# A change to a kernel

A Trainium2 kernel in Tile. Each change is traced through the code before it is run; then its result is given, and at the end why.

## The inputs

From the reference program:

~~~python
D_MODEL = 2048
BATCH = 1
SEQ = 256
DEPTH = 1
LRU_WIDTH = D_MODEL
LRU_HEADS = 16
LRU_HEAD_DIM = LRU_WIDTH // LRU_HEADS
CONV_W = 4
LRU_C = 8.0
HEAD_DIM = 128
N_Q_HEADS = 16
N_KV_HEADS = 4
GQA_GROUP = N_Q_HEADS // N_KV_HEADS
WINDOW = 128
ATTN_WIDTH = N_Q_HEADS * HEAD_DIM
KV_WIDTH = N_KV_HEADS * HEAD_DIM
N_BRANCHES = 2
C_IN = 2 * LRU_WIDTH + ATTN_WIDTH + 2 * KV_WIDTH + N_BRANCHES * D_MODEL
SPLITS = tuple(np.cumsum([LRU_WIDTH, LRU_WIDTH, ATTN_WIDTH, KV_WIDTH, KV_WIDTH]).tolist())
FFN_HIDDEN = int(math.ceil(8 * D_MODEL / 3 / 256) * 256)
N_MOD = 6
EPS = 1e-6
kernel_name = "hybrid_rglru_swa_sink_adaln_block"
_drawn_inputs = setup_inputs
def setup_inputs(seed: int = 0) -> dict:
    key = jax.random.key(seed)
    ks = jax.random.split(key, 24)
    f32 = jnp.float32
    def nrm(k, shape, scale):
        return jax.random.normal(k, shape, f32) * scale
    a0 = jax.random.uniform(ks[11], (DEPTH, LRU_WIDTH), f32, 0.9, 0.999)
    p0 = a0 ** (1.0 / LRU_C)
    lru_lambda = jnp.log(p0) - jnp.log1p(-p0)
    return {
        "x": nrm(ks[0], (BATCH, SEQ, D_MODEL), 1.0),
        "c": nrm(ks[1], (BATCH, D_MODEL), 1.0),
        "ada_w": nrm(ks[2], (DEPTH, D_MODEL, N_MOD * D_MODEL), D_MODEL ** -0.5),
        "ada_b": nrm(ks[3], (DEPTH, N_MOD * D_MODEL), 0.01),
        "norm1_g": 1.0 + nrm(ks[4], (DEPTH, D_MODEL), 0.02),
        "w_in": nrm(ks[5], (DEPTH, D_MODEL, C_IN), D_MODEL ** -0.5),
        "b_in": nrm(ks[6], (DEPTH, C_IN), 0.01),
        "conv_w": nrm(ks[7], (DEPTH, CONV_W, LRU_WIDTH), CONV_W ** -0.5),
        "conv_b": nrm(ks[8], (DEPTH, LRU_WIDTH), 0.01),
        "lru_wa": nrm(ks[9], (DEPTH, LRU_HEADS, LRU_HEAD_DIM, LRU_HEAD_DIM), LRU_HEAD_DIM ** -0.5),
        "lru_ba": nrm(ks[10], (DEPTH, LRU_WIDTH), 0.01),
        "lru_wx": nrm(ks[12], (DEPTH, LRU_HEADS, LRU_HEAD_DIM, LRU_HEAD_DIM), LRU_HEAD_DIM ** -0.5),
        "lru_bx": nrm(ks[13], (DEPTH, LRU_WIDTH), 0.01),
        "lru_lambda": lru_lambda,
        "sinks": nrm(ks[14], (DEPTH, N_Q_HEADS), 0.5),
        "w_lru_out": nrm(ks[15], (DEPTH, LRU_WIDTH, D_MODEL), LRU_WIDTH ** -0.5),
        "w_attn_out": nrm(ks[16], (DEPTH, ATTN_WIDTH, D_MODEL), ATTN_WIDTH ** -0.5),
        "w_o": nrm(ks[17], (DEPTH, D_MODEL, D_MODEL), D_MODEL ** -0.5),
        "norm2_g": 1.0 + nrm(ks[18], (DEPTH, D_MODEL), 0.02),
        "w_ffn_in": nrm(ks[19], (DEPTH, D_MODEL, 2 * FFN_HIDDEN), D_MODEL ** -0.5),
        "w_ffn_out": nrm(ks[20], (DEPTH, FFN_HIDDEN, D_MODEL), FFN_HIDDEN ** -0.5),
        "final_g": 1.0 + nrm(ks[21], (D_MODEL,), 0.02),
    }
def setup_inputs(seed=0):
    import zlib
    import numpy as np
    out = dict(_drawn_inputs(seed))
    spreads = {}
    factors = {'ada_b': 2.782,
     'norm1_g': 4.259,
     'b_in': 4.816,
     'conv_b': 5.821,
     'lru_ba': 40.35,
     'lru_bx': 27.97,
     'sinks': 7.97,
     'norm2_g': 4.583,
     'final_g': 7.701}
    for name, (base, spread) in spreads.items():
        noise = np.random.default_rng([zlib.crc32(name.encode()), seed]).standard_normal(out[name].shape)
        drawn = base * np.exp(spread * noise) if base else spread * noise
        out[name] = __import__('jax').numpy.asarray(drawn.astype(out[name].dtype))
    for name, factor in factors.items():
        out[name] = (out[name] * factor).astype(out[name].dtype)
    return out
~~~

## The kernel

This version passes the check below. Parts that the changes do not touch are left out, as marked.

~~~python
import math
from contextlib import ExitStack
import concourse.bass as bass
import concourse.tile as tile
from concourse import mybir
from concourse.masks import make_identity
from concourse._compat import with_exitstack
F32 = mybir.dt.float32
F32R = mybir.dt.float32r
AF = mybir.ActivationFunctionType
ALU = mybir.AluOpType
AX = mybir.AxisListType
PSUM = bass.MemoryType.PSUM
P = 128
D = 2048
S = 256
NK = D // P
HID = 5632
NH = HID // P
EPS = 1e-6
NEG = -1.0e30
QK = 128 ** -0.5
CH = 1024
V_C, V_N1, V_N2 = 0, 16, 32
V_BIN = 48
V_CW = V_BIN + 88
V_CB = V_CW + 64
V_BA, V_BX, V_LAM = V_CB + 16, V_CB + 32, V_CB + 48
V_ADA = V_CB + 64
V_SINK = V_ADA + 96
NV = V_SINK + 16
SL_U, SL_LG, SL_Q, SL_K, SL_V, SL_GL, SL_GA = 0, 4, 8, 12, 13, 14, 18
ADA_T = (0, 1, 2, 3, 4)
AHEAD, N_HI, N_LO, N_ADA, N_B4 = 6, 4, 3, 2, 25
N_K = 1
N_WARM = (6, 15, 5)
N_PIECES, N_F, K_FIRST = 3, 4, 2
H_0 = 2.0
H_US = 0.07
AHEAD_T = 2.5
SLACK = (2.0, 2.0)
LATE = 1.0
T_START = (31.0, 33.0)
N_SPARE = 5
T_PE, T_DVE, T_ACT, T_DMA = 2.62 / 1024, 1.13 / 1024, 0.95 / 1024, 1.46 / 1024
@with_exitstack
def hybrid_layer(
    ctx: ExitStack, tc, vecs, x_t, ada_k, ada_t, ada_g, w_in, bv_row, bm_row, bg_row, lru_w, w_lru, w_att, w_o,
    w_f1, w_f2a, w_f2b, w_f2c, fg_row, out,
):
    nc = tc.nc
    ctx.enter_context(tc.manual_schedule())
    const = ctx.enter_context(tc.tile_pool(name="const", bufs=1))
    wp = ctx.enter_context(tc.tile_pool(name="wp", bufs=1))
    hp = ctx.enter_context(tc.tile_pool(name="hp", bufs=1))
    bp = ctx.enter_context(tc.tile_pool(name="bp", bufs=N_B4))
    ap_ = ctx.enter_context(tc.tile_pool(name="ap", bufs=1))
    sp = ctx.enter_context(tc.tile_pool(name="sp", bufs=2))
    ps_w = ctx.enter_context(tc.tile_pool(name="ps_w", bufs=4, space=PSUM))
    ps_m = ctx.enter_context(tc.tile_pool(name="ps_m", bufs=4, space=PSUM))
    dp = ctx.enter_context(tc.tile_pool(name="dp", bufs=1, space=bass.MemoryType.DRAM))
    used = {"b4": 0, "m": 0}
    room = {"b4": N_B4 - 1, "m": 4}
    def free(b4=0, m=0):
        used["b4"] -= b4
        used["m"] -= m
    def b4(name, dt=F32, shape=(4, S)):
        used["b4"] += 1
        return bp.tile([P, *shape], dt, tag="b4", name=name)
    def wtile(name):
        return ps_w.tile([P, 2, S], F32, tag="w", name=name)
    def mtile(name):
        used["m"] += 1
        return ps_m.tile([P, 512], F32, tag="m", name=name)
    def f32(ap):
        return ap.bitcast(F32)
    def rows(t):
        return slice(t * P, (t + 1) * P)
    def early_root():
        nc.scalar.activation(sp.tile([P, 1], F32, tag="st", name="early"), eps_t, AF.Sqrt)
    vec = const.tile([P, NV], F32, name="vec")
    nc.sync.dma_start(vec, vecs)
    def load_x(name):
        ts = []
        for q in range(4):
            t = b4(f"{name}{q}")
            nc.sync.dma_start(t, x_t[:, 4 * q:4 * q + 4, :])
            ts.append(t)
        return ts
    xT = load_x("xT")
    first = [b4(f"ak{i}", F32, (NK // 2, P)) for i in range(2)]
    for i in range(2):
        nc.sync.dma_start(first[i], ada_k[i])
    ones = const.tile([P, P], F32, name="ones")
    nc.vector.memset(ones, 1.0)
    eps_t = const.tile([P, 1], F32, name="eps_t")
    nc.vector.memset(eps_t, EPS)
    ident = const.tile([P, P], F32, name="ident")
    make_identity(nc, ident)
    def keep_warm(n):
        warm = mtile("warm")
        for _ in range(n):
            nc.tensor.matmul(warm[:, 0:P], lhsT=ones, rhs=ones, start=True, stop=True)
        free(m=1)
    keep_warm(N_WARM[0])
    cact = const.tile([P, NK], F32, name="cact")
    nc.scalar.activation(cact, vec[:, V_C:V_C + NK], AF.Silu)
    early_root()
    crow = ap_.tile([P, D], F32, tag="pal", name="crow")
    c_ps = []
    for i in range(4):
        cs = slice(i * 512, (i + 1) * 512)
        nc.vector.tensor_tensor(
            crow[:, cs].rearrange("p (j n) -> p j n", n=P), ident.unsqueeze(1).broadcast_to([P, 4, P]),
            cact[:, 4 * i:4 * i + 4].unsqueeze(2).broadcast_to([P, 4, P]), op=ALU.mult,
        )
        c_ps.append(mtile(f"c_ps{i}"))
        nc.tensor.matmul(c_ps[i], lhsT=ones, rhs=crow[:, cs], start=True, stop=True)
    sqx = [b4(f"sqx{q}") for q in range(4)]
    def squares(q):
        for h in ((slice(0, 4),) if q < 3 else (slice(0, 2), slice(2, 4))):
            nc.scalar.activation(sqx[q][:, h, :], xT[q][:, h, :], AF.Square)
        a = sqx[q]
        for n in (2, 1):
            nc.vector.tensor_tensor(a[:, 0:n, :], a[:, 0:n, :], a[:, n:2 * n, :], op=ALU.add)
        if q in (1, 2):
            nc.vector.tensor_tensor(a[:, 0, :], a[:, 0, :], sqx[q - 1][:, 0, :], op=ALU.add)
    def c_rows(a, b):
        for i in range(a, b):
            nc.vector.tensor_copy(crow[:, i * 512:(i + 1) * 512], c_ps[i])
            free(m=1)
    keep_warm(N_WARM[1])
    c_rows(0, 1)
    squares(0)
# ... lines 135 to 138 left out
    squares(3)
    sc_ps = wtile("sc_ps")[:, 0, 0:P]
    def sum_first(a, b):
        for k in range(a, b):
            nc.tensor.matmul(
                sc_ps, lhsT=cact[:, k:k + 1].broadcast_to([P, P]), rhs=first[k // 8][:, k % 8, :],
                start=k == 0, stop=k == NK - 1,
            )
    clock = {"pe": 0.0, "dve": 0.0, "act": 0.0, "dma": 0.0, "slack": SLACK[0]}
    def charge(dve=0.0, act=0.0):
        clock["dve"] = max(clock["dve"], clock["pe"]) + dve
        clock["act"] = max(clock["act"], clock["pe"]) + act
    def load_time(cols):
        clock["dma"] = max(clock["dma"], clock["pe"]) + cols * T_DMA
        return clock["dma"] + 2
# ... lines 154 to 156 left out
    def run_posts():
        for g in list(posts):
            try:
                charge(*next(g))
            except StopIteration:
                posts.remove(g)
    class Side:
        def __init__(self, gen, most=1):
            self.gen, self.most = gen, most
            self.cost = next(gen)
        def fits(self):
            c = self.cost
            return all(n == 0 or used[k] + n <= room[k] for k, n in zip(("b4", "m"), c[2:4])) and (len(c) < 5 or c[4]())
        def advance(self, force=False):
            if self.cost is None or not (force or self.fits()):
                return False
            charge(*self.cost[:2])
            self.cost = next(self.gen, None)
            return True
        def finish_to(self, there):
            while not there():
                assert self.advance(True)
        def finish(self, meanwhile):
            while self.cost is not None:
                if not self.advance():
                    clock["pe"] += 1
                    meanwhile()
    def run_sides(end):
        for s in sides:
            for _ in range(s.most):
                if s.cost is None:
                    break
                if max(clock["dve"], clock["pe"]) + s.cost[0] > end + clock["slack"]:
                    if s.fits():
                        return
                    break
                if max(clock["act"], clock["pe"]) + s.cost[1] > end + clock["slack"] or not s.advance():
                    break
    items = []
    live = {}
    at = {"load": 0, "hi": 0, "lo": 0}
    def do_load(i):
        src, cols = items[i][0], items[i][1]
        raw = wp.tile([P, CH], F32, tag="raw", name=f"raw{i}", bufs=AHEAD - 1)
        nc.sync.dma_start(raw[:, :cols], src)
        live[i] = [raw, None, None, load_time(cols)]
    def do_hi(i):
        cols, keep = items[i][1], items[i][4]
        if keep:
            hi = b4(f"hi{i}", F32R, (CH,))
        else:
            hi = wp.tile([P, CH], F32R, tag="hi", name=f"hi{i}", bufs=N_HI)
        nc.scalar.copy(hi[:, :cols], live[i][0][:, :cols])
        clock["act"] = max(clock["act"], live[i][3])
        charge(0, cols * T_ACT)
        live[i][1], live[i][3] = hi, clock["act"]
    def do_lo(i):
        cols, keep = items[i][1], items[i][4]
        if keep:
            lo = b4(f"lo{i}", F32R, (CH,))
        else:
            lo = wp.tile([P, CH], F32R, tag="lo", name=f"lo{i}", bufs=N_LO)
        raw, hi = live[i][0], live[i][1]
        nc.vector.tensor_tensor(lo[:, :cols], raw[:, :cols], f32(hi[:, :cols]), op=ALU.subtract)
        clock["dve"] = max(clock["dve"], live[i][3])
        charge(cols * T_DVE, 0)
        live[i][2], live[i][3] = lo, clock["dve"]
        live[i][0] = None
    def upto(what, fn, n):
        while at[what] < min(n, len(items)):
            fn(at[what])
            at[what] += 1
    def step(i):
# ... lines 230 to 242 left out
        if post is not None:
            posts.append(post())
    def in_rows_of(bank):
        return bank.rearrange("p j n -> p (j n)")
    def mm3(ps, l, r, start, stop):
        (lh, ll), (rh, rl) = l, r
        nc.tensor.matmul(ps, lhsT=lh, rhs=rh, start=start, stop=False, skip_group_check=True)
        nc.tensor.matmul(ps, lhsT=lh, rhs=rl, start=False, stop=False, skip_group_check=True)
        nc.tensor.matmul(ps, lhsT=ll, rhs=rh, start=False, stop=stop, skip_group_check=True)
    def add_slab(slab, name, act, k0, k1, post, in_rows=False, before=None, late=0):
        banks = []
        def products(a, b):
            def go(hi, lo):
                if a == k0 + late and before is not None:
                    before()
                if a == k0:
                    banks.extend(wtile(f"{name}_{k0}_{i}") for i in range(2))
                parts = [(kt, f) for kt in range(a, b) for f in range(2 if in_rows else 4)]
                if b == k1:
                    parts.sort(key=lambda p: p[1])
                for kt, f in parts:
                    first, last = kt == k0, kt == k1 - 1
                    ah, al = act(kt)
                    c0 = (kt - a) * 512
                    if in_rows:
                        w = (hi[:, c0:c0 + 512], lo[:, c0:c0 + 512])
                        mm3(banks[f].rearrange("p j n -> p (j n)"), (ah[:, rows(f)], al[:, rows(f)]), w, first, last)
                    else:
                        cs = slice(c0 + f * P, c0 + (f + 1) * P)
                        mm3(banks[f // 2][:, f % 2, :], (hi[:, cs], lo[:, cs]), (ah, al), first and f % 2 == 0, last)
            return go
        for a in range(k0, k1, 2):
            b = min(a + 2, k1)
            items.append((
                slab[:, a * 512:b * 512], (b - a) * 512, products(a, b), (lambda: post(banks)) if b == k1 else None,
                False, 1,
            ))
    modc = const.tile([P, 6, NK], F32, name="modc")
    class Halves:
        def __init__(self, srcs):
            self.srcs, self.got, self.n, self.own = srcs, [], 0, 0
            self.spare, self.limit, self.ahead = lambda: False, len(srcs), AHEAD_T
        def fetch(self):
            while self.n < min(len(self.srcs), self.limit) and clock["dma"] < clock["pe"] + self.ahead:
                if self.own < N_ADA:
                    t = wp.tile([P, CH], F32, tag="araw", name=f"aw{self.n}", bufs=N_ADA)
# ... lines 289 to 298 left out
        def here(self):
            return bool(self.got) and self.got[0][2] < clock["pe"] + LATE
        def take(self):
            t, kind, _ = self.got.pop(0)
            if kind == "own":
                self.own -= 1
            else:
                free(b4=1)
            return t
    cols_done = set()
# ... lines 309 to 329 left out
    h_both = hp.tile([P, NK, 2, S], F32R, tag="h", name="h_both")
    h_hi, h_lo = h_both[:, :, 0, :], h_both[:, :, 1, :]
    def hact(kt):
        while kt not in h_done:
            if not hmod.advance() and not ada.advance():
                clock["pe"] += 1
                halves.fetch()
        return h_hi[:, kt, :], h_lo[:, kt, :]
    normed = set()
    h_done = set()
    def x_norm(kt, n):
        x = xT[kt // 4][:, kt % 4:kt % 4 + n, :]
        nc.vector.tensor_tensor(x, x, rx.unsqueeze(1).broadcast_to([P, n, S]), op=ALU.mult)
        normed.update(range(kt, kt + n))
    hx = {}
    def h_f32(kt):
        tj = hx[kt] = sp.tile([P, S], F32, tag="t2", name=f"hx{kt}")
        nc.scalar.activation(
            tj, xT[kt // 4][:, kt % 4, :], AF.Identity, bias=modc[:, 0, kt:kt + 1], scale=modc[:, 1, kt:kt + 1],
        )
    def h_low(kt):
        nc.vector.tensor_tensor(h_lo[:, kt, :], hx[kt], f32(h_hi[:, kt, :]), op=ALU.subtract)
        h_done.add(kt)
    def modulated():
        for kt in range(2):
# ... lines 355 to 363 left out
        for kt in range(2, NK):
# ... lines 365 to 373 left out
        free(b4=4)
        make_mask()
    START = [s + g for g in range(4) for s in (SL_U, SL_LG)] + [SL_K, SL_V] + list(range(SL_Q, SL_Q + 4))
    ready = set()
    acc, ga = {}, {}
    def start_post(i, s):
        def post(banks):
            if i == 0:
                acc[s] = b4(f"acc{s}")
            a = acc[s]
            if i > 0:
                for b in range(2):
                    a2 = a[:, 2 * b:2 * b + 2, :]
                    nc.vector.tensor_tensor(a2, banks[b], a2, op=ALU.add)
                yield 1.2, 0
            elif s == SL_V:
                for b in range(2):
                    nc.vector.tensor_tensor(
                        a[:, 2 * b:2 * b + 2, :], banks[b], bvb[0].rearrange("p (j n) -> p j n", n=S), op=ALU.add
                    )
                yield 1.2, 0
            else:
                for f in range(4):
                    v = V_BIN + 4 * s + f
                    nc.scalar.activation(a[:, f, :], banks[f // 2][:, f % 2, :], AF.Identity, bias=vec[:, v:v + 1])
                yield 0, 1.6
            if i == 0 and s == SL_V:
                free(b4=1)
            if i == N_PIECES - 1:
                ready.add(s)
        return post
    def piece_ready(i):
        def before():
            if i == N_PIECES - 1:
                sides[:0] = mix
                halves.spare = lambda: False
                clock["slack"] = SLACK[1]
        return before
    bvb = []
    def load_bias():
        bvb.append(b4("bvb", F32, (512,)))
        nc.sync.dma_start(bvb[0], bv_row.partition_broadcast(P))
    class First:
        def __init__(self, slabs):
            self.slabs, self.w, self.banks = slabs, {}, []
        def load(self, kt):
            for n, s in enumerate(self.slabs):
                if n % 2 == 0:
                    t = b4(f"wf{kt}{n}", F32, (2, 512))
                self.w[kt, n] = t[:, n % 2, :]
                nc.sync.dma_start(t[:, n % 2, :], w_in[s][:, kt * 512:(kt + 1) * 512])
# ... lines 425 to 437 left out
        def post(self, n):
            for _ in start_post(0, self.slabs[n])(self.banks[n]):
                pass
            if n > 1:
                free(m=2)
# ... lines 443 to 465 left out
    def ada_rows():
# ... lines 467 to 471 left out
        pa = ap_.tile([P, D], F32, tag="pal", name="pa")
        nc.gpsimd.memset(pa, 0.0)
        nc.sync.dma_start(pa[0:1, :], bg_row)
        for kt in range(NK):
# ... lines 476 to 491 left out
    nsp = const.tile([P, NK], F32, name="nsp")
    psp = const.tile([P, NK], F32, name="psp")
    def decay(_):
        lam = vec[:, V_LAM:V_LAM + NK]
        e_ = sp.tile([P, NK], F32, tag="sm", name="e_")
        z_ = sp.tile([P, NK], F32, tag="sm2", name="z_")
        w_ = sp.tile([P, NK], F32, tag="sm3", name="w_")
# ... lines 499 to 502 left out
        nc.scalar.activation(z_, z_, AF.Exp, scale=-1.0)
# ... lines 504 to 522 left out
    def lru(g):
# ... lines 524 to 541 left out
        waiting = []
        def sigmoids():
            for ps, dst, i, vb in waiting:
                for j in range(2):
                    h = 4 * g + 2 * i + j
                    nc.scalar.activation(dst[:, 2 * i + j, :], ps[:, j, :], AF.Sigmoid, bias=vec[:, vb + h:vb + h + 1])
            waiting.clear()
            free(m=2)
        for i in range(2):
# ... lines 551 to 553 left out
            for w, dst, vb in ((0, r, V_BA), (1, ig, V_BX)):
                ps = mtile(f"lr{g}{w}{i}").rearrange("p (j n) -> p j n", n=S)
                for j in range(2):
# ... lines 557 to 559 left out
                    )
                waiting.append((ps, dst, i, vb))
        free(b4=1)
        yield 0, 1.4
# ... lines 564 to 586 left out
        free(b4=5)
# ... lines 588 to 593 left out
        free(b4=1)
        y_hi[g], y_lo[g] = yh, yl
    masks = []
    def make_mask():
        mask = sp.tile([P, 256], F32, tag="rx", name="mask", bufs=1)
        masks.append(mask)
        nc.vector.memset(mask, 0.0)
        nc.gpsimd.affine_select(
            out=mask[:, 0:P], in_=mask[:, 0:P], compare_op=ALU.is_gt, fill=NEG, base=0,
            pattern=[[1, P]], channel_multiplier=-1,
        )
        nc.gpsimd.affine_select(
            out=mask[:, P:256], in_=mask[:, P:256], compare_op=ALU.is_ge, fill=NEG, base=0,
            pattern=[[-1, P]], channel_multiplier=1,
        )
    at_hi, at_lo = {}, {}
    def attention(g):
# ... lines 611 to 615 left out
        for blk in range(2):
# ... lines 617 to 639 left out
            mx = sp.tile([P, 4], F32, tag="mx", name=f"mx{g}{blk}")
            nm = sp.tile([P, 4], F32, tag="nm", name=f"nm{g}{blk}")
            den = sp.tile([P, 4], F32, tag="den", name=f"den{g}{blk}")
            es = sp.tile([P, 4], F32, tag="es", name=f"es{g}{blk}")
# ... lines 644 to 650 left out
            for j in range(4):
                nc.scalar.activation(sc[:, j, :], sc[:, j, :], AF.Exp, bias=nm[:, j:j + 1], accum_out=den[:, j:j + 1])
            yield 0.8 + 0.3 * blk, 0
            nc.vector.tensor_tensor(den, den, es, op=ALU.add)
            nc.vector.reciprocal(den, den)
            for j in range(4):
                nc.vector.tensor_scalar(sc[:, j, :], sc[:, j, :], den[:, j:j + 1], None, op0=ALU.mult)
            yield 0, 0, 0, blk + 1
            pts, pTs = [], []
            for kb in range(blk + 1):
                pt = mtile(f"pt{g}{blk}{kb}")
                for j in range(4):
                    nc.tensor.transpose(pt[:, j * P:(j + 1) * P], sc[:, j, kb * P:(kb + 1) * P], ident)
                pts.append(pt)
            yield 0, 0.55 * (blk + 1)
            for kb in range(blk + 1):
                pT = sp.tile([P, 512], F32, tag="t2", name=f"pT{g}{blk}{kb}")
                nc.scalar.copy(pT, pts[kb])
                pTs.append(pT)
            free(m=blk + 1)
            yield 0, 0, 0, 1
            po = mtile(f"o{g}{blk}")
            for kb in range(blk + 1):
                nc.tensor.matmul(po, lhsT=vt[:, kb, g * P:(g + 1) * P], rhs=pTs[kb], start=kb == 0, stop=kb == blk)
            pov = po.rearrange("p (j n) -> p j n", n=P)
            dst = slice(blk * P, (blk + 1) * P)
            yield 0, 0.55
            nc.scalar.copy(oh[:, :, dst], pov)
            yield 0.6, 0
            nc.vector.tensor_tensor(ol[:, :, dst], pov, f32(oh[:, :, dst]), op=ALU.subtract)
            free(m=1)
        free(b4=2)
        at_hi[g], at_lo[g] = oh, ol
    def mixers(todo):
        for f, g in todo:
            yield from f(g)
    gl, m_hi, m_lo = {}, {}, {}
    bias = {}
    def load_gate_bias(s):
        def before():
            bias[s] = sp.tile([P, 512], F32, tag="bm", name=f"bm{s}", bufs=1)
            nc.sync.dma_start(bias[s], bm_row[(s - SL_GL) * 512:(s - SL_GL + 1) * 512].partition_broadcast(P))
        return before
    def gate_post(s, i, to):
        def post(banks):
            dst, b = b4(f"gate{s}", F32, (2, 512)), bias.pop(s)
            for t in range(2):
                nc.vector.tensor_tensor(dst[:, t, :], in_rows_of(banks[t]), b, op=ALU.add)
            yield 1.4, 0
            nc.scalar.activation(dst, dst, AF.Sigmoid)
            to[i] = dst
            yield 0, 1.1
        return post
    def gated(banks, g):
        for t in range(2):
            nc.vector.tensor_tensor(g[:, t, :], in_rows_of(banks[t]), g[:, t, :], op=ALU.mult)
    def lru_post(s):
        def post(banks):
            if s == 3:
                free(b4=8)
                halves.spare = lambda: len(halves.got) - halves.own < N_SPARE and (
                    len(at_lo) == 4 or used["b4"] + 4 <= room["b4"]
                )
            gated(banks, gl[s])
            yield 1.4, 0
        return post
    def turned(rows_, name):
        pts = [mtile(f"{name}{i}").rearrange("p (j n) -> p j n", n=S) for i in range(2)]
        for j in range(4):
            for t in range(2):
                nc.tensor.transpose(pts[j // 2][:, j % 2, rows(t)], rows_[:, t, j * P:(j + 1) * P], ident)
        return pts
    def parts_of(pts, hi, lo):
        for i in range(2):
            nc.scalar.copy(hi[:, 2 * i:2 * i + 2, :], pts[i])
        yield 0, 1.2
        for i in range(2):
            nc.vector.tensor_tensor(lo[:, 2 * i:2 * i + 2, :], pts[i], f32(hi[:, 2 * i:2 * i + 2, :]), op=ALU.subtract)
        free(m=2)
        yield 1.4, 0
    def att_post(s):
        def post(banks):
            gated(banks, ga[s])
            yield 1.4, 0
            nc.vector.tensor_tensor(ga[s], ga[s], gl[s], op=ALU.add)
            yield 1.13, 0
            yield 0, 0
            pts = turned(ga[s], f"mt{s}")
            yield 0, 0
            mh, ml = b4(f"mh{s}", F32R), b4(f"ml{s}", F32R)
            yield from parts_of(pts, mh, ml)
            m_hi[s], m_lo[s] = mh, ml
            free(b4=2)
        return post
    def force(g):
        return any([m.advance() for m in mix])
    def of(his, los, until=None):
        def act(kt):
            g = kt // 4
            while until is not None and g not in los:
                assert until(g), (used, [x.cost for x in mix])
            while until is None and g not in los:
                run_posts()
            return his[kt // 4][:, kt % 4, :], los[kt // 4][:, kt % 4, :]
        return act
    for i in range(4):
        add_slab(w_in[SL_GL + i], f"wgl{i}", hact, 0, NK, gate_post(SL_GL + i, i, gl), True, load_gate_bias(SL_GL + i), 4)
    yact = of(y_hi, y_lo, lambda g: force(g))
    aact = of(at_hi, at_lo, lambda g: force(g))
    for s in range(4):
        add_slab(w_lru[s], f"wl{s}", yact, 0, NK, lru_post(s), True)
    for i in range(4):
        add_slab(w_in[SL_GA + i], f"wga{i}", hact, 0, NK, gate_post(SL_GA + i, i, ga), True, load_gate_bias(SL_GA + i), 4)
    for s in range(4):
        add_slab(w_att[s], f"wa{s}", aact, 0, NK, att_post(s), True)
    x1d = dp.tile([S, D], F32, name="x1d")
    x1T, second = [], {}
    def o_post(s):
        def post(banks):
            if s == 0:
                x1T.extend(load_x("x1T"))
                second["fs"] = b4("fs2")
            if s == 3:
                second_norm(banks)
                return
            if s == 2:
                early_root()
            yield 0, 0
            for f in range(4):
                xf = x1T[s][:, f, :]
                nc.vector.scalar_tensor_tensor(
                    xf, banks[f // 2][:, f % 2, :], modc[:, 2, 4 * s + f:4 * s + f + 1], xf,
                    op0=ALU.mult, op1=ALU.add,
                )
            yield 1.3, 0
            sq = b4(f"sq{s}")
            nc.scalar.activation(sq, x1T[s], AF.Square)
            yield 0, 0.95
            nc.vector.tensor_reduce(second["fs"][:, s, :], sq.rearrange("p k s -> p s k"), axis=AX.X, op=ALU.add)
            yield 1.14, 0
        return post
    mact = of(m_hi, m_lo)
    def x_first():
        ada.finish(halves.fetch)
    for s in range(4):
        add_slab(w_o[s], f"wo{s}", mact, 0, NK, o_post(s), before=x_first if s == 3 else None)
    pts = {}
    def rows_of(i, of_w=False):
        s, t = divmod(i, 2)
        pt = wtile(f"ptx{i}").rearrange("p j n -> p (j n)") if of_w else mtile(f"ptx{i}")
        for j in range(4):
            nc.tensor.transpose(pt[:, j * P:(j + 1) * P], x1T[s][:, j, rows(t)], ident)
        pts[i] = (pt, 0 if of_w else 1)
    def rows_out(i):
        s, t = divmod(i, 2)
        pt, m = pts.pop(i)
        xr = b4(f"xr{i}", F32, (512,))
        nc.scalar.copy(xr, pt)
        nc.sync.dma_start(x1d[rows(t), s * 512:(s + 1) * 512], xr)
        free(b4=1, m=m)
    h2 = {}
    def second_norm(banks):
        sides[:] = [ada_ffn]
        fs = second["fs"]
        both = h2["both"] = hp.tile([P, NK, 2, S], F32R, tag="h", name="h2_both")
        hh, hl = both[:, :, 0, :], both[:, :, 1, :]
        ps = mtile("r2_ps")[:, 0:S]
        for s in range(3):
            nc.tensor.matmul(ps, lhsT=ones, rhs=fs[:, s, :], start=s == 0, stop=False, skip_group_check=True)
        sq = b4("sq3")
        for f in range(4):
            xf = x1T[3][:, f, :]
            nc.vector.scalar_tensor_tensor(
                xf, banks[f // 2][:, f % 2, :], modc[:, 2, 12 + f:13 + f], xf, op0=ALU.mult, op1=ALU.add
            )
            nc.scalar.activation(sq[:, f, :], xf, AF.Square)
        for f in range(4):
            nc.tensor.matmul(ps, lhsT=ones, rhs=sq[:, f, :], start=False, stop=f == 3, skip_group_check=True)
        r2 = b4("r2")[:, 0, :]
        nc.scalar.activation(r2, ps, AF.Sqrt, bias=eps_t, scale=1.0 / D)
        nc.vector.reciprocal(r2, r2)
        free(m=1)
        for i in range(6):
            rows_of(i, i in (3, 4))
        for i in range(4):
            rows_out(i)
            if i < 2:
                rows_of(6 + i)
        def scaled(p):
            for kt in (2 * p, 2 * p + 1):
                xk = x1T[kt // 4][:, kt % 4, :]
                nc.vector.scalar_tensor_tensor(xk, xk, modc[:, 4, kt:kt + 1], r2, op0=ALU.mult, op1=ALU.mult)
        def high(p):
            for kt in (2 * p, 2 * p + 1):
                nc.scalar.activation(
                    hh[:, kt, :], x1T[kt // 4][:, kt % 4, :], AF.Identity, bias=modc[:, 3, kt:kt + 1]
                )
        def low(p):
            for kt in (2 * p, 2 * p + 1):
                nc.vector.scalar_tensor_tensor(
                    hl[:, kt, :], x1T[kt // 4][:, kt % 4, :], modc[:, 3, kt:kt + 1], f32(hh[:, kt, :]),
                    op0=ALU.add, op1=ALU.subtract,
                )
        def rest():
            for p in range(NK // 2):
                if 0 < p < 4:
                    rows_out(4 + p)
                for stage, ahead in ((low, 2), (scaled, 3), (high, 3)):
                    if p + ahead < NK // 2:
                        stage(p + ahead)
                yield 1.33, 1.4
        scaled(0)
        high(0)
        rows_out(4)
        low(0)
        scaled(1)
        high(1)
        low(1)
        scaled(2)
        high(2)
        charge(3.5, 1.6)
        posts.append(rest())
    f_hi, f_lo, silu = {}, {}, {}
    def h2act(kt):
        return h2["both"][:, kt, 0, :], h2["both"][:, kt, 1, :]
    def gate_f_post(s):
        def post(banks):
            sg = silu[s] = b4(f"sg{s}", F32, (2, 512))
            for t in range(2):
                nc.scalar.activation(sg[:, t, :], in_rows_of(banks[t]), AF.Silu)
            yield 0, 1.3
        return post
    def up_f_post(s):
        def post(banks):
            sg = silu.pop(s)
            for t in range(2):
                nc.vector.tensor_tensor(sg[:, t, :], in_rows_of(banks[t]), sg[:, t, :], op=ALU.mult)
            yield 1.4, 0
            yield 0, 0
            pts = turned(sg, f"ft{s}_")
            yield 0, 0
            fh, fl = b4(f"fh{s}", F32R), b4(f"fl{s}", F32R)
            yield from parts_of(pts, fh, fl)
            f_hi[s], f_lo[s] = fh, fl
        return post
    for s in range(11):
        add_slab(w_f1[s], f"fg{s}", h2act, 0, NK, gate_f_post(s), True)
        add_slab(w_f1[11 + s], f"fu{s}", h2act, 0, NK, up_f_post(s), True)
    fact = of(f_hi, f_lo)
    fin = {}
    def last_first():
        ada_ffn.finish(streams[-1].fetch)
        last = hp.tile([P, 4, D], F32, tag="h", name="last")
        fin["x2"], fin["fg"] = last[:, 0:2, :], last[:, 2, :]
        fin["ss"] = const.tile([P, 2, 5], F32, name="ss3")
        for n in range(3):
            for t in range(2):
                pool, tag = ((ps_w, "w"), (ps_m, "m"))[n // 2]
                fin[t, n] = pool.tile([P, 512], F32, tag=tag, name=f"pf{t}{n}")
    def fetch_last():
        yield 0, 0
        nc.sync.dma_start(fin["fg"], fg_row.partition_broadcast(P))
        for t in range(2):
            yield 0, 0
            nc.sync.dma_start(fin["x2"][:, t, :], x1d[rows(t), :])
    N_HOLD = 4
    EARLY = NH - 2 * N_HOLD
    def out_products(jobs, t2=(0, 1), hold=None, after=None):
        def go(hi, lo):
            if hold is not None:
                hold.extend((hi, lo, j) for j in jobs)
            if jobs[0][0] == 0 and jobs[0][1] == 0:
                last_first()
                sides.append(Side(fetch_last()))
            for t in t2:
                for kt in sorted({j[0] for j in jobs}):
                    ah, al = fact(kt)
                    mine = [j for j in jobs if j[0] == kt]
                    for k, (l, w) in enumerate(((ah, hi), (ah, lo), (al, hi))):
                        for _, n, c0 in mine:
                            if (t, n) not in fin:
                                fin[t, n] = mtile(f"pl{t}")
                            nc.tensor.matmul(
                                fin[t, n], lhsT=l[:, rows(t)], rhs=w[:, c0:c0 + 512], start=kt == 0 and k == 0,
                                stop=kt == (EARLY if (t, n) == (1, 3) else NH) - 1 and k == 2,
                            )
            if after is not None:
                after()
        return go
    def add_block(t, ps, c0, cols, dst=None):
        x2 = fin["x2"][:, t, c0:c0 + cols]
        y = sp.tile([P, 512], F32, tag="t2", name=f"y{t}_{c0}")[:, :cols]
        nc.vector.tensor_tensor(y, ps, bcs[5][:, c0:c0 + cols], op=ALU.mult)
        dst = x2 if dst is None else dst
        nc.vector.tensor_tensor(dst, y, x2, op=ALU.add)
        return y, dst
    def residual(t, n):
        y, x2 = add_block(t, fin[t, n], n * 512, 512)
        yield
        nc.scalar.activation(y, x2, AF.Square, accum_out=fin["ss"][:, t, n:n + 1])
    def first_blocks():
        for n in range(3):
            for t in range(2):
                g = residual(t, n)
                next(g)
                yield 1.2, 0
                next(g, None)
                yield 0, 0.7
        for t in range(2):
            x2 = fin["x2"][:, t, :3 * 512]
            nc.vector.tensor_tensor(x2, x2, fin["fg"][:, :3 * 512], op=ALU.mult)
            yield 1.7, 0
    for kt in range(0, NH, 2):
        for i in range(2):
            items.append((w_f2a[kt + i], CH, out_products([(kt + i, 0, 0), (kt + i, 1, 512)]), None, False, 1))
        items.append((
            w_f2b[kt // 2], CH, out_products([(kt, 2, 0), (kt + 1, 2, 512)]),
            first_blocks if kt == NH - 2 else None, False, 1,
        ))
    held = []
    def root(t, ss, bias):
        r = sp.tile([P, 1], F32, tag="r3", name=f"r3{t}")
        nc.scalar.activation(r, ss, AF.Sqrt, bias=bias, scale=1.0 / D)
        return r
    def finish_first():
        for _ in residual(0, 3):
            pass
        st = sp.tile([P, 1], F32, tag="st", name="st30")
        nc.vector.tensor_reduce(st, fin["ss"][:, 0, 0:4], axis=AX.X, op=ALU.add)
        r = root(0, st, eps_t)
        nc.vector.reciprocal(r, r)
        x2, fg, o = fin["x2"][:, 0, :], fin["fg"], out[rows(0), :]
# ... lines 983 to 987 left out
    def early_rows():
        add_block(1, fin[1, 3], 3 * 512, 512)
        early_root()
        yield 1.2, 0
    def last_rows():
        for i in range(2):
            ps = fin["late", i] = wtile(f"late{i}")[:, 0, :]
            for n, (hi, lo, (kt, _, c0)) in enumerate(held):
                mm3(
                    ps, [a[:, rows(1)] for a in fact(kt)], [w[:, c0 + i * 256:c0 + (i + 1) * 256] for w in (hi, lo)],
                    n == 0, n == len(held) - 1,
                )
    def finish_last():
# ... lines 1001 to 1006 left out
        nc.scalar.activation(y, z, AF.Square, accum_out=ss[:, 4:5])
        pre = sp.tile([P, 1], F32, tag="st", name="st31")
# ... lines 1009 to 1024 left out
    for kt in range(0, NH, 2):
# ... lines 1026 to 1039 left out
    halves = Halves([
        ada_t[ADA_T.index(m), kt, :, j * CH:(j + 1) * CH] for group in cols for j in range(2) for m, kt in group
    ])
    ada = Side(ada_cols(cols, halves), 3)
    hmod = Side(modulated(), 2)
    def fetch_to(n):
        halves.spare, halves.limit, halves.ahead = lambda: halves.n < n, n, 1e9
        halves.fetch()
    fetch_to(2)
# ... lines 1049 to 1051 left out
    sum_first(0, NK // 2)
    ssc = mtile("ssc")
    for t in range(2):
        for q in (2, 3):
            nc.tensor.matmul(
                ssc[:, t:t + 1], lhsT=sqx[q][:, 0, rows(t)], rhs=ones[:, 0:1], start=q == 2, stop=q == 3,
                skip_group_check=True,
            )
    rc = sp.tile([P, 2], F32, tag="rc", name="rc")
    nc.scalar.activation(rc, ssc[:, 0:2], AF.Sqrt, bias=eps_t, scale=1.0 / D)
    free(m=1)
    sum_first(NK // 2, NK)
    def until(cols):
        while not cols <= cols_done:
            ada.advance(True)
    ada.advance(True)
    ada.advance(True)
    nc.vector.reciprocal(rc, rc)
    diag = sqx[0][:, 2, :]
    nc.vector.tensor_scalar(diag[:, rows(0)], ident, rc[:, 0:1], None, op0=ALU.mult)
    nc.scalar.activation(diag[:, rows(1)], ident, AF.Copy, scale=rc[:, 1:2])
    rx_ps = mtile("rx_ps")[:, 0:S]
    nc.tensor.matmul(rx_ps, lhsT=ones, rhs=diag, start=True, stop=True)
    keep_warm(N_WARM[2])
    rx = sp.tile([P, S], F32, tag="rx", name="rx", bufs=1)
    nc.scalar.copy(rx, rx_ps)
    dst = modc[:, 1, 0:1]
    nc.vector.tensor_tensor_reduce(
        out=sqx[0][:, 1, 0:P], in0=sc_ps, in1=ident, op0=ALU.mult, op1=ALU.add, scale=1.0,
        scalar=vec[:, V_ADA + NK:V_ADA + NK + 1], accum_out=dst,
    )
    nc.vector.scalar_tensor_tensor(dst, dst, 1.0, vec[:, V_N1:V_N1 + 1], op0=ALU.add, op1=ALU.mult)
    cols_done.add((1, 0))
    until({(0, 0)})
    x0 = xT[0][:, 0, :]
    nc.vector.scalar_tensor_tensor(x0, x0, dst, rx_ps, op0=ALU.mult, op1=ALU.mult)
    hx[0] = sp.tile([P, S], F32, tag="t2", name="hx0")
    nc.vector.tensor_scalar(hx[0], x0, modc[:, 0, 0:1], None, op0=ALU.add)
    normed.update((0, 1))
    free(b4=6, m=1)
    for n in range(N_F):
        begin.products(0, n)
    for _ in range(3):
        hmod.advance(True)
    upto("load", do_load, 2)
    until({(0, 1), (1, 1)})
    hmod.advance(True)
    fetch_to(10)
    for n in range(N_F):
# ... lines 1101 to 1104 left out
    upto("lo", do_lo, 1)
    hmod.advance(True)
    for n in range(2):
        begin.post(n)
# ... lines 1109 to 1118 left out
    halves.spare = lambda: len(halves.got) - halves.own < N_SPARE
    halves.limit, halves.ahead = len(halves.srcs), AHEAD_T
    streams.append(halves)
    sides.extend((hmod, ada, ada_ffn))
    for i in range(len(items)):
        step(i)
    finish_first()
    finish_last()
def _layout(i):
    import numpy as np
    f = lambda n: np.asarray(i[n])
    col = lambda v: v.reshape(-1, P).T
    def slabs(w):
        n = w.shape[1] // 512
        return w.reshape(NK, P, n, 512).transpose(2, 1, 0, 3).reshape(n, P, NK * 512)
    def pairs(w):
        return w.reshape(NH // 2, 2, P, 512).transpose(0, 2, 1, 3).reshape(NH // 2, P, CH)
    ada_w, ada_b = f("ada_w")[0], f("ada_b")[0]
    vecs = np.concatenate(
        [col(f("c")[0]), col(f("norm1_g")[0]), col(f("norm2_g")[0]), col(f("b_in")[0])]
        + [col(f("conv_w")[0, k]) for k in range(4)]
        + [col(f("conv_b")[0]), col(f("lru_ba")[0]), col(f("lru_bx")[0]), col(f("lru_lambda")[0]), col(ada_b)]
        + [np.broadcast_to(f("sinks")[0], (P, 16))],
        axis=1,
    )
    a_t = np.stack([ada_w[:, m * D:(m + 1) * D].T.reshape(NK, P, D) for m in ADA_T])
    lru = np.stack([f("lru_wa")[0], f("lru_wx")[0]]).reshape(2, 4, 4, P, P).transpose(1, 3, 0, 2, 4)
    w2 = f("w_ffn_out")[0]
    a_k = ada_w[:, D:D + P].reshape(2, NK // 2, P, P).transpose(0, 2, 1, 3)
    made = {
        "vecs": vecs, "x_t": f("x")[0].T.reshape(NK, P, S).transpose(1, 0, 2), "ada_k": a_k,
        "ada_t": a_t, "ada_g": ada_w[:, 5 * D:].reshape(NK, P, D),
        "w_in": slabs(f("w_in")[0]), "bv_row": f("b_in")[0, 6656:7168], "bm_row": f("b_in")[0, 7168:], "bg_row": ada_b[None, 5 * D:], "lru_w": lru,
        "w_lru": slabs(f("w_lru_out")[0]), "w_att": slabs(f("w_attn_out")[0]), "w_o": slabs(f("w_o")[0]),
        "w_f1": slabs(f("w_ffn_in")[0]), "w_f2a": w2[:, :CH].reshape(NH, P, CH),
        "w_f2b": pairs(w2[:, CH:CH + 512]), "w_f2c": pairs(w2[:, CH + 512:]),
        "fg_row": f("final_g"),
    }
    return {k: np.ascontiguousarray(v) for k, v in made.items()}
def kernel(**inputs):
    import concourse.bacc as _bacc
    from concourse.bass_utils import run_bass_kernel_spmd as _run
    nc = _bacc.Bacc("TRN2", target_bir_lowering=False, num_devices=1)
    arrays, args = {}, []
    for name, a in _layout(inputs).items():
        arrays[f"in_{name}_dram"] = a
        args.append(
            nc.dram_tensor(f"in_{name}_dram", a.shape, mybir.dt.from_np(a.dtype), kind="ExternalInput").ap()
        )
    args.append(nc.dram_tensor("out_dram", (S, D), F32, kind="ExternalOutput").ap())
    with tile.TileContext(nc) as tc:
        hybrid_layer(tc, *args)
    r = _run(nc, [arrays], core_ids=[0])
    return r.results[0]["out_dram"].reshape(1, S, D)
~~~

## The check

Each version is built for the chip and then run in the instruction-level simulator with its race detector on. The run must end, and the outputs must be finite and agree with the reference within bounds. A version can fail by a data race, a semaphore race, a deadlock, NaN or inf, wrong values, a read of memory that it has not written, or a refusal by the build. The simulator fills memory that was never written with NaN and refuses most reads of bytes that still belong to an earlier tile. Tile gives a tile its slot at its first write; tiles of one tag take their slots in the order in which the code first writes them, while other ready work may be reordered; a deadlock over slots is found when the kernel is built.

## Change 1, to the kernel above

~~~diff
--- before.py
+++ after.py
@@ -34,6 +34,7 @@
 AHEAD, N_HI, N_LO, N_ADA, N_B4 = 6, 4, 3, 2, 25
 N_K = 1
 N_WARM = (6, 15, 5)
+N_WARM_2 = (2, 5)
 N_PIECES, N_F, K_FIRST = 3, 4, 2
 H_0 = 2.0
 H_US = 0.07
@@ -45,7 +46,7 @@
 T_PE, T_DVE, T_ACT, T_DMA = 2.62 / 1024, 1.13 / 1024, 0.95 / 1024, 1.46 / 1024
 @with_exitstack
 def hybrid_layer(
-    ctx: ExitStack, tc, vecs, x_t, ada_k, ada_t, ada_g, w_in, bv_row, bm_row, bg_row, lru_w, w_lru, w_att, w_o,
+    ctx: ExitStack, tc, vecs, x_t, x_r, ada_k, ada_t, ada_g, w_in, bv_row, bm_row, bg_row, lru_w, w_lru, w_att, w_o,
     w_f1, w_f2a, w_f2b, w_f2c, fg_row, out,
 ):
     nc = tc.nc
@@ -761,112 +762,142 @@
         add_slab(w_lru[s], f"wl{s}", yact, 0, NK, lru_post(s), True)
     for i in range(4):
         add_slab(w_in[SL_GA + i], f"wga{i}", hact, 0, NK, gate_post(SL_GA + i, i, ga), True, load_gate_bias(SL_GA + i), 4)
+    g1 = []
+    g1d = dp.tile([NK, P], F32, name="g1d")
+    def gate_rows():
+        while not {(2, kt) for kt in range(NK)} <= cols_done:
+            ada.advance(True)
+        ps = mtile("g1_ps")
+        nc.tensor.transpose(ps[0:NK, 0:P], modc[:, 2, :], ident)
+        row = sp.tile([P, S], F32, tag="t2", name="g1_row")
+        nc.scalar.copy(row[0:NK, 0:P], ps[0:NK, 0:P])
+        free(m=1)
+        nc.sync.dma_start(g1d, row[0:NK, 0:P])
+        for i in range(2):
+            g1.append(b4(f"g1{i}", F32, (CH,)))
+            nc.sync.dma_start(
+                g1[i], g1d[8 * i:8 * i + 8, :].rearrange("k p -> (k p)").partition_broadcast(P)
+            )
     for s in range(4):
         add_slab(w_att[s], f"wa{s}", aact, 0, NK, att_post(s), True)
     x1d = dp.tile([S, D], F32, name="x1d")
-    x1T, second = [], {}
+    xr, x1T, pts = [], {}, {}
+    ss2 = const.tile([P, 2, 4], F32, name="ss2")
+    def load_rows():
+        for s in range(4):
+            xr.append(b4(f"xr{s}", F32, (2, 512)))
+            nc.sync.dma_start(xr[s], x_r[:, s * 512:(s + 1) * 512].rearrange("(t p) n -> p t n", p=P))
+    def w_o_first():
+        load_rows()
+        gate_rows()
+    def keep_rows(s):
+        nc.sync.dma_start(x1d[:, s * 512:(s + 1) * 512].rearrange("(t p) n -> p t n", p=P), xr[s])
+    def g1_of(s):
+        return g1[s // 2][:, s % 2 * 512:(s % 2 + 1) * 512]
     def o_post(s):
         def post(banks):
-            if s == 0:
-                x1T.extend(load_x("x1T"))
-                second["fs"] = b4("fs2")
             if s == 3:
                 second_norm(banks)
                 return
             if s == 2:
                 early_root()
-            yield 0, 0
-            for f in range(4):
-                xf = x1T[s][:, f, :]
-                nc.vector.scalar_tensor_tensor(
-                    xf, banks[f // 2][:, f % 2, :], modc[:, 2, 4 * s + f:4 * s + f + 1], xf,
-                    op0=ALU.mult, op1=ALU.add,
-                )
-            yield 1.3, 0
-            sq = b4(f"sq{s}")
-            nc.scalar.activation(sq, x1T[s], AF.Square)
-            yield 0, 0.95
-            nc.vector.tensor_reduce(second["fs"][:, s, :], sq.rearrange("p k s -> p s k"), axis=AX.X, op=ALU.add)
-            yield 1.14, 0
+            y = b4(f"yo{s}", F32, (2, 512))
+            for t in range(2):
+                nc.vector.tensor_tensor(y[:, t, :], in_rows_of(banks[t]), g1_of(s), op=ALU.mult)
+            yield 1.4, 0
+            nc.vector.tensor_tensor(xr[s], xr[s], y, op=ALU.add)
+            yield 1.13, 0
+            for t in range(2):
+                nc.scalar.activation(y[:, t, :], xr[s][:, t, :], AF.Square, accum_out=ss2[:, t, s:s + 1])
+            keep_rows(s)
+            free(b4=1)
+            yield 0, 1.6
         return post
     mact = of(m_hi, m_lo)
     def x_first():
         ada.finish(halves.fetch)
     for s in range(4):
-        add_slab(w_o[s], f"wo{s}", mact, 0, NK, o_post(s), before=x_first if s == 3 else None)
-    pts = {}
-    def rows_of(i, of_w=False):
-        s, t = divmod(i, 2)
-        pt = wtile(f"ptx{i}").rearrange("p j n -> p (j n)") if of_w else mtile(f"ptx{i}")
-        for j in range(4):
-            nc.tensor.transpose(pt[:, j * P:(j + 1) * P], x1T[s][:, j, rows(t)], ident)
-        pts[i] = (pt, 0 if of_w else 1)
-    def rows_out(i):
-        s, t = divmod(i, 2)
-        pt, m = pts.pop(i)
-        xr = b4(f"xr{i}", F32, (512,))
-        nc.scalar.copy(xr, pt)
-        nc.sync.dma_start(x1d[rows(t), s * 512:(s + 1) * 512], xr)
-        free(b4=1, m=m)
+        add_slab(w_o[s], f"wo{s}", mact, 0, NK, o_post(s), True, (w_o_first, None, None, x_first)[s], 6 if s == 0 else 0)
+    def turn(p, of_w=False):
+        pt = wtile(f"pt{p}") if of_w else mtile(f"pt{p}").rearrange("p (j n) -> p j n", n=S)
+        for j in range(2):
+            for t in range(2):
+                c = (2 * p + j) % 4 * P
+                nc.tensor.transpose(pt[:, j, rows(t)], xr[p // 2][:, t, c:c + P], ident)
+        pts[p] = (pt, 0 if of_w else 1)
+    def turned_copy(p, eng):
+        pt, m = pts.pop(p)
+        x1T[p] = b4(f"x1T{p}", F32, (2, S))
+        eng(x1T[p], pt)
+        free(m=m)
     h2 = {}
     def second_norm(banks):
         sides[:] = [ada_ffn]
-        fs = second["fs"]
         both = h2["both"] = hp.tile([P, NK, 2, S], F32R, tag="h", name="h2_both")
         hh, hl = both[:, :, 0, :], both[:, :, 1, :]
-        ps = mtile("r2_ps")[:, 0:S]
-        for s in range(3):
-            nc.tensor.matmul(ps, lhsT=ones, rhs=fs[:, s, :], start=s == 0, stop=False, skip_group_check=True)
-        sq = b4("sq3")
-        for f in range(4):
-            xf = x1T[3][:, f, :]
-            nc.vector.scalar_tensor_tensor(
-                xf, banks[f // 2][:, f % 2, :], modc[:, 2, 12 + f:13 + f], xf, op0=ALU.mult, op1=ALU.add
-            )
-            nc.scalar.activation(sq[:, f, :], xf, AF.Square)
-        for f in range(4):
-            nc.tensor.matmul(ps, lhsT=ones, rhs=sq[:, f, :], start=False, stop=f == 3, skip_group_check=True)
-        r2 = b4("r2")[:, 0, :]
-        nc.scalar.activation(r2, ps, AF.Sqrt, bias=eps_t, scale=1.0 / D)
-        nc.vector.reciprocal(r2, r2)
-        free(m=1)
-        for i in range(6):
-            rows_of(i, i in (3, 4))
-        for i in range(4):
-            rows_out(i)
-            if i < 2:
-                rows_of(6 + i)
-        def scaled(p):
-            for kt in (2 * p, 2 * p + 1):
-                xk = x1T[kt // 4][:, kt % 4, :]
-                nc.vector.scalar_tensor_tensor(xk, xk, modc[:, 4, kt:kt + 1], r2, op0=ALU.mult, op1=ALU.mult)
+        for p in range(4):
+            turn(p)
+        y = b4("yo3", F32, (2, 512))
+        for t in range(2):
+            nc.vector.tensor_tensor(y[:, t, :], in_rows_of(banks[t]), g1_of(3), op=ALU.mult)
+            nc.vector.tensor_tensor(xr[3][:, t, :], xr[3][:, t, :], y[:, t, :], op=ALU.add)
+            nc.scalar.activation(y[:, t, :], xr[3][:, t, :], AF.Square, accum_out=ss2[:, t, 3:4])
+            if t == 0:
+                turned_copy(0, nc.scalar.copy)
+        keep_rows(3)
+        turn(4, True)
+        sr = sp.tile([P, 2], F32, tag="rc", name="sr")
+        turned_copy(1, nc.vector.tensor_copy)
+        nc.vector.tensor_reduce(sr, ss2, axis=AX.X, op=ALU.add)
+        nc.scalar.activation(sr, sr, AF.Sqrt, bias=eps_t, scale=1.0 / D)
+        nc.vector.reciprocal(sr, sr)
+        turn(5)
+        turn(6)
+        r2, diag = b4("r2")[:, 0, :], y[:, 0, 0:S]
+        nc.vector.tensor_scalar(diag[:, rows(0)], ident, sr[:, 0:1], None, op0=ALU.mult)
+        nc.scalar.activation(diag[:, rows(1)], ident, AF.Copy, scale=sr[:, 1:2])
+        r2_ps = wtile("r2_ps")[:, 0, :]
+        keep_warm(N_WARM_2[0])
+        nc.tensor.matmul(r2_ps, lhsT=ones, rhs=diag, start=True, stop=True)
+        keep_warm(N_WARM_2[1])
+        def scaled(p, r):
+            if p in pts:
+                (pt, m), x1T[p] = pts.pop(p), b4(f"x1T{p}", F32, (2, S))
+            else:
+                pt, m = x1T[p], 0
+            for j in range(2):
+                nc.vector.scalar_tensor_tensor(
+                    x1T[p][:, j, :], pt[:, j, :], modc[:, 4, 2 * p + j:2 * p + j + 1], r, op0=ALU.mult, op1=ALU.mult
+                )
+            free(m=m)
         def high(p):
-            for kt in (2 * p, 2 * p + 1):
-                nc.scalar.activation(
-                    hh[:, kt, :], x1T[kt // 4][:, kt % 4, :], AF.Identity, bias=modc[:, 3, kt:kt + 1]
-                )
+            for j in range(2):
+                kt = 2 * p + j
+                nc.scalar.activation(hh[:, kt, :], x1T[p][:, j, :], AF.Identity, bias=modc[:, 3, kt:kt + 1])
         def low(p):
-            for kt in (2 * p, 2 * p + 1):
+            for j in range(2):
+                kt = 2 * p + j
                 nc.vector.scalar_tensor_tensor(
-                    hl[:, kt, :], x1T[kt // 4][:, kt % 4, :], modc[:, 3, kt:kt + 1], f32(hh[:, kt, :]),
+                    hl[:, kt, :], x1T[p][:, j, :], modc[:, 3, kt:kt + 1], f32(hh[:, kt, :]),
                     op0=ALU.add, op1=ALU.subtract,
                 )
         def rest():
+            turn(7)
             for p in range(NK // 2):
-                if 0 < p < 4:
-                    rows_out(4 + p)
-                for stage, ahead in ((low, 2), (scaled, 3), (high, 3)):
-                    if p + ahead < NK // 2:
-                        stage(p + ahead)
+                if p + 2 < NK // 2:
+                    low(p + 2)
+                if p + 3 < NK // 2:
+                    scaled(p + 3, r2)
+                    high(p + 3)
                 yield 1.33, 1.4
-        scaled(0)
+        scaled(0, r2_ps)
         high(0)
-        rows_out(4)
+        nc.scalar.copy(r2, r2_ps)
         low(0)
-        scaled(1)
+        scaled(1, r2)
         high(1)
         low(1)
-        scaled(2)
+        scaled(2, r2)
         high(2)
         charge(3.5, 1.6)
         posts.append(rest())
@@ -1146,7 +1177,7 @@
     w2 = f("w_ffn_out")[0]
     a_k = ada_w[:, D:D + P].reshape(2, NK // 2, P, P).transpose(0, 2, 1, 3)
     made = {
-        "vecs": vecs, "x_t": f("x")[0].T.reshape(NK, P, S).transpose(1, 0, 2), "ada_k": a_k,
+        "vecs": vecs, "x_t": f("x")[0].T.reshape(NK, P, S).transpose(1, 0, 2), "x_r": f("x")[0], "ada_k": a_k,
         "ada_t": a_t, "ada_g": ada_w[:, 5 * D:].reshape(NK, P, D),
         "w_in": slabs(f("w_in")[0]), "bv_row": f("b_in")[0, 6656:7168], "bm_row": f("b_in")[0, 7168:], "bg_row": ada_b[None, 5 * D:], "lru_w": lru,
         "w_lru": slabs(f("w_lru_out")[0]), "w_att": slabs(f("w_attn_out")[0]), "w_o": slabs(f("w_o")[0]),
~~~

### Trace

1. The diff, hunk by hunk.
 - `N_WARM_2 = (2, 5)` is a new constant, and `x_r` is a new DRAM input `[256, 2048]`.
 - `gate_rows` is new: a transpose of `modc[:, 2, :]` into an `m` bank, a copy to a `t2` tile, a store to `g1d`, and two broadcast loads into `b4` tiles.
 - `load_rows`, `keep_rows` and `g1_of` are new: four `xr` tiles (tag `b4`) and stores to `x1d`.
 - `o_post` now works on rows: multiply by gate 1, add, Square with `accum_out` into `ss2[:, t, s]`.
 - The `w_o` slabs become `in_rows=True`, with `before=w_o_first` and `late=6` on slab 0.
 - `turn` and `turned_copy` replace `rows_of` and `rows_out`; `pt` banks come from `m` or `w`.
 - `second_norm` is rewritten, with eight turns, `r2_ps` in tag `w`, and two `keep_warm` calls in tag `m`.
 - `_layout` adds `x_r` between `x_t` and `ada_k`.

2. Argument order. `kernel` passes the dictionary in insertion order. The dictionary has `vecs, x_t, x_r, ada_k`, and the signature has `vecs, x_t, x_r, ada_k`. They agree.

3. The row layout of `w_o`. With `in_rows`, the products loop has `f in range(2)` and writes `banks[f]` as `[128, 512]`, lhsT being 128 token columns of `ah`. Bank t therefore holds tokens t*128 onward and 512 model columns. `xr[s]` is `[p, t, n]` from `x_r[:, s*512:...]` rearranged `(t p) n -> p t n`, which is the same layout. `g1_of(s)` takes half `s % 2` of `g1[s // 2]`, so s=0 gives columns 0–511, s=1 gives 512–1023 and s=3 the upper half of `g1[1]`. Each matches.

4. Gate rows. `modc[:, 2, :]` is `[128, 16]`; its transpose is `[16, 128]` in `ps[0:NK, 0:P]`. ScalarE may read PSUM and writes SBUF. `g1d` row k holds model columns k*128 onward; `g1d[8*i:8*i+8]` flattened is 1024 values. Are the reads of `g1d` ordered after its store? `g1d` is a Tile tile in DRAM, so the dependency is tracked. Who writes `modc[:, 2, :]`? The loop `while not {(2, kt) ...} <= cols_done` forces `ada` first. The body of `ada_cols` is left out, so its own details stay undecided.

5. When is `w_o_first` called? The test is `a == k0 + late`, with a = 0, 2, 4, 6, so it fires at a=6. `o_post(0)` runs only after b == 16, so `g1` and `xr` exist by then. For s=3, late is 0 and `x_first` fires at a=0. For s=1 and 2, `before` is None.

6. Statistics. `ss2[:, t, s]` is written by `o_post` for s = 0, 1, 2 and by `second_norm` for s=3, both t values. `tensor_reduce(sr, ss2, axis=X)` reads all eight afterwards. `sr` is `[128, 2]`, one value per token of each block. `diag` places `sr` on the diagonal, and ones times diag gives the token scale along the free dimension in every partition. The values agree with the old `r2`.

7. Turn indexing. For p=0, c is 0 and 128 from `xr[0]`; for p=3, c is 256 and 384 from `xr[1]`; for p=7, c is 256 and 384 from `xr[3]`. Turns 0–3 read `xr[0]` and `xr[1]`, finished by earlier posts. Turns 6 and 7 read `xr[3]` after its add in code order. Closed.

8. Operand legality. `scaled(0, r2_ps)` has `x1T[0]` in SBUF and `r2_ps` in PSUM; `scaled(2, r2)` has `pt` in PSUM and `r2` in SBUF. The Trainium skill's PSUM page allows a VectorE instruction one tensor input from PSUM, so both are legal.

9. The `w` slots (four). Slab 3 holds two through `banks`. Slab 2's pair has been read by its post. `pt4` and `r2_ps` take that pair. No shortage here.

10. The `m` slots (four, `bufs=4`), followed in code order through `second_norm`:
 - `turn(0)` to `turn(3)`: pt0, pt1, pt2, pt3 fill all four.
 - `turned_copy(0, nc.scalar.copy)`: the only reader of pt0, so its slot comes free.
 - `turn(4, True)`: taken from `w`.
 - `turned_copy(1, nc.vector.tensor_copy)`: pt1's slot comes free.
 - `turn(5)` and `turn(6)`: these take the two freed slots. Live now: pt2, pt3, pt5, pt6, which is four of four.
 - `keep_warm(N_WARM_2[0])`: `warm = mtile("warm")`, a fifth tile of tag `m`, first written by its first matmul.
 
 The counter agrees: `used["m"]` gains 4, loses 2, gains 2, then gains 1, reaching 5 against `room` 4. The counter only steers `fits`; nothing in `mtile` refuses.

11. What frees a slot for `warm`? The next release in the tag must be that of pt2, pt3, pt5 or pt6. pt2 is read only in `scaled(2, r2)`, since `p in pts` is true for p=2; pt3, pt5 and pt6 are read in `scaled(p + 3, r2)` inside `rest`, still later. Every one of these takes `r2` as an operand. `r2` is written by `nc.scalar.copy(r2, r2_ps)`, and `r2_ps` by `nc.tensor.matmul(r2_ps, lhsT=ones, rhs=diag, ...)`. That matmul stands after `keep_warm(N_WARM_2[0])` on TensorE.

12. Can the order be escaped? The kernel enters `tc.manual_schedule()`, so the written order on each engine is the one to expect. The Trainium skill's TensorE page says matmuls stay in program order and only weight loads are pulled ahead, so the chip does not pass the stalled warm matmul either. The ring is: warm matmul waits for pt2's slot, pt2 waits for `scaled(2, r2)`, that waits for `r2`, that waits for the `r2_ps` matmul, and that stands behind the warm matmul. If the builder moved the `r2_ps` matmul ahead as ready work in another pool, the ring would open; the printed lines give no sign of that under a manual schedule.

13. Could an earlier tile lessen the count? The attention and LRU sides are finished by then (the `w_lru` and `w_att` slabs need their results), and any other live `m` tile would only worsen it. The old block used `r2_ps` as an `m` tile first and turned six tiles with two in `w`, releasing before each further turn; the new block lacks such a release before `warm`.

14. Remaining places. `b4`: `xr` 4, `g1` 2, `yo` 1, `r2` 1 and `x1T` up to 8 give 16 of 25 slots, with the `m_hi`/`m_lo` tiles already read by slab 3. Tag `rc` has two buffers, ample for `sr`. `x1d` stores precede the loads in `fetch_last` and are tracked.

15. Weighing. Layout, values and operands close. The one finding is the fifth `m` tile ahead of the matmul on which every release depends, met on every in-order schedule. The forecast is a slot deadlock found at build time, with the builder's possible reordering as the residual doubt.

Verdict before the run: it deadlocks (chance of passing: 10 in 100).

### Result

The version deadlocked.

~~~text
DeadlockException: Deadlock detected!
Tile warm_8050 (needed by I-8051, InstMatmult from kernel.py::104) is waiting for a slot of tag 'm' of pool 'ps_m' (bufs=4); all of that tag's slots are held by pt2_8005, pt3_8010, pt5_8036, pt6_8041.
Tile raw283_8140 (needed by I-8141, InstDMACopy from kernel.py::202) is waiting for a slot of tag 'raw' of pool 'wp' (bufs=5); all of that tag's slots are held by raw278_7940, raw279_7958, raw280_7976, raw281_8078, raw282_8110.
If the tiles on a line above must be live at the same time, raise bufs= for their tag or give some of them another tag.
  line 1200, in kernel: with tile.TileContext(nc) as tc:
~~~

## Trying a fix

Steps 10 to 12 found this ring: `warm_8050` is the fifth `m` tile beside pt2_8005, pt3_8010, pt5_8036 and pt6_8041; the waiting raw283_8140 is likely only its consequence. `turn(6)` must follow both warm-ups, leaving them a slot without undoing either.

~~~diff
--- before.py
+++ after.py
@@ -853,5 +853,4 @@
         nc.vector.reciprocal(sr, sr)
         turn(5)
-        turn(6)
         r2, diag = b4("r2")[:, 0, :], y[:, 0, 0:S]
         nc.vector.tensor_scalar(diag[:, rows(0)], ident, sr[:, 0:1], None, op0=ALU.mult)
@@ -861,4 +860,5 @@
         nc.tensor.matmul(r2_ps, lhsT=ones, rhs=diag, start=True, stop=True)
         keep_warm(N_WARM_2[1])
+        turn(6)
         def scaled(p, r):
             if p in pts:
~~~

At the first warm-up only pt2, pt3 and pt5 are held, so each `warm` in turn fits the fourth slot and pt6 takes it afterwards. `turn(7)` then waits for pt2, which `scaled(2, r2)` releases without needing `turn(7)`. The `w` count stays at four. The values were never simulated, and left-out code fills `modc`; a second fault there is the main doubt. Chance of passing: 84 in 100.

The patched version passed the check.

The run confirms that moving `turn(6)` cures the ring for the check (the patched version was not run on a chip). The cause's "must follow both warm-ups" is too strong: behind the first warm-up is enough, since the second can then wait for pt2 with the `r2_ps` matmul already ahead of it. That follows from the printed lines; a version with that place was not run. The early issue of `turn(6)` is given up. That left-out code fills the gate part of `modc` was a guess.

## Why change 1 failed

A tile needs a free slot of its tag before its first write, which the message shows; the order on TensorE comes from the code's `manual_schedule()`. Before the change no filler matmul stood in `second_norm`. The old `r2_ps` bank was read before the turns, and each of the last two turns followed a `rows_out`, whose copy waited for nothing later on TensorE.

On a chip. The build stops while the instructions are being ordered, so no program exists and nothing reaches a chip.

The trace in hindsight. The forecast was right. Steps 10 to 12 decided it. Step 14's "16 of 25 slots" counts only the tiles that it lists; `b4` slots held by the code in the left-out lines were not counted. The passing run shows that no shortage of that tag stops the patched version. Step 4 left `ada_cols` open, as its lines are left out; the patched version's values agree with the reference, so no fault showed there. The result settles the doubt in step 12: the builder did not move the `r2_ps` matmul ahead.

To carry over. When an instruction is the first to write a tile, count the live tiles of that tag at that line and, if they fill the tag, check that at least one of their releases does not depend, directly or through other engines, on that instruction or on one ordered behind it.
